# A change to a kernel

A Trainium2 kernel in Tile. Each change is traced through the code before it is run; then its result is given, and at the end why.

## The inputs

From the reference program:

~~~python
D_MODEL = 1024
BATCH = 1
SEQ = 1024
DEPTH = 2
DEC_BATCH = 8
DEC_SEQ = 16
PAST_LEN = 256
CHUNK = 64
Q_BLOCK = 128
D_POOL = D_MODEL // 2
POOL_WINDOWS = (2, 4, 8, 16)
N_POOL_GROUPS = 4
POOL_GROUP = D_POOL // N_POOL_GROUPS
POOL_HIST = max(POOL_WINDOWS) - 1
N_HEADS = 8
HEAD_DIM = 64
QK_DIM = 2 * HEAD_DIM
V_DIM = 2 * HEAD_DIM
Q_WIDTH = N_HEADS * QK_DIM
D_ATT = N_HEADS * V_DIM
ROPE_THETA = 10000.0
LN_EPS = 1e-5
RMS_EPS = 1e-5
ALPHA = (2 * DEPTH) ** 0.25
BETA = (8 * DEPTH) ** -0.25
IN_WIDTHS = (D_POOL, D_POOL, Q_WIDTH, Q_WIDTH, D_ATT, D_ATT, D_MODEL, D_MODEL)
IN_SPLITS = tuple(int(s) for s in np.cumsum(IN_WIDTHS)[:-1])
D_IN = sum(IN_WIDTHS)
kernel_name = "pool_diffattn_deepnorm_stream_step"
_drawn_inputs = setup_inputs
def setup_inputs(seed: int = 0) -> dict:
    key = jax.random.key(seed)
    ks = jax.random.split(key, 20)
    f32 = jnp.float32
    nrm = lambda k, shp: jax.random.normal(k, shp, f32)
    return {
        'x_prompt': nrm(ks[0], (BATCH, SEQ, D_MODEL)),
        'x_sample': nrm(ks[1], (DEC_BATCH, DEC_SEQ, D_MODEL)),
        'cache_k': nrm(ks[2], (DEPTH, DEC_BATCH, PAST_LEN, N_HEADS, QK_DIM)),
        'cache_v': nrm(ks[3], (DEPTH, DEC_BATCH, PAST_LEN, N_HEADS, V_DIM)),
        'state_pool': nrm(ks[4], (DEPTH, DEC_BATCH, POOL_HIST, D_POOL)),
        'ln_in_g': 1.0 + 0.02 * nrm(ks[5], (D_MODEL,)),
        'ln_in_b': 0.02 * nrm(ks[6], (D_MODEL,)),
        'w_in': nrm(ks[7], (DEPTH, D_MODEL, D_IN)) * D_MODEL ** -0.5,
        'w_pool': nrm(ks[8], (DEPTH, N_POOL_GROUPS, POOL_GROUP, POOL_GROUP)) * POOL_GROUP ** -0.5,
        'pool_scale': 1.0 + 0.02 * nrm(ks[9], (DEPTH, D_POOL)),
        'lambda_qk': 0.1 * nrm(ks[10], (DEPTH, 4, HEAD_DIM)),
        'subln_w': 1.0 + 0.02 * nrm(ks[11], (DEPTH, V_DIM)),
        'w_a': nrm(ks[12], (DEPTH, D_POOL, D_MODEL)) * (D_POOL ** -0.5) * BETA,
        'w_b': nrm(ks[13], (DEPTH, D_ATT, D_MODEL)) * (D_ATT ** -0.5) * BETA,
        'w_o': nrm(ks[14], (DEPTH, D_MODEL, D_MODEL)) * (D_MODEL ** -0.5) * BETA,
        'ln_g': 1.0 + 0.02 * nrm(ks[15], (DEPTH, D_MODEL)),
        'ln_b': 0.02 * nrm(ks[16], (DEPTH, D_MODEL)),
    }
def setup_inputs(seed=0):
    import zlib
    import numpy as np
    out = dict(_drawn_inputs(seed))
    spreads = {}
    factors = {'state_pool': 4.568,
     'ln_in_g': 2.679,
     'pool_scale': 23.392,
     'lambda_qk': 8.0,
     'subln_w': 54.395,
     'ln_in_b': 3.227}
    for name, (base, spread) in spreads.items():
        noise = np.random.default_rng([zlib.crc32(name.encode()), seed]).standard_normal(out[name].shape)
        drawn = base * np.exp(spread * noise) if base else spread * noise
        out[name] = __import__('jax').numpy.asarray(drawn.astype(out[name].dtype))
    for name, factor in factors.items():
        out[name] = (out[name] * factor).astype(out[name].dtype)
    return out
~~~

## The kernel

This version passes the check below. Parts that the changes do not touch are left out, as marked.

~~~python
import math
from contextlib import ExitStack
import numpy as np
import concourse.bass as bass
import concourse.tile as tile
from concourse import mybir
from concourse.masks import make_identity
from concourse._compat import with_exitstack
F32 = mybir.dt.float32
F32R = mybir.dt.float32r
AF = mybir.ActivationFunctionType
ALU = mybir.AluOpType
AX = mybir.AxisListType
P = 128
D = 1024
SEQ = 1024
DEPTH = 2
DB = 8
DS = 16
PAST = 256
T = SEQ + DB * DS
NT = T // P
NG = 3
GW = T // NG
H = 8
KD = D // P
HIST = 15
WINDOWS = (2, 4, 8, 16)
LN_EPS = 1e-5
RMS_EPS = 1e-5
ALPHA = (2 * DEPTH) ** 0.25
NEG = -1.0e30
U_PX, U_PG, U_Q, U_K, U_GA, U_GB, U_AG = 0, 4, 8, 16, 24, 32, 40
NU = 48
NB = 6
NW = 3
NS = 2
@with_exitstack
def trunk(ctx, tc, a):
    nc = tc.nc
    V, S, G, PE = nc.vector, nc.scalar, nc.gpsimd, nc.tensor
    dma = nc.sync.dma_start
    const = ctx.enter_context(tc.tile_pool(name="const", bufs=1))
    small = ctx.enter_context(tc.tile_pool(name="small", bufs=3))
    xp = ctx.enter_context(tc.tile_pool(name="xp", bufs=1))
    wp = ctx.enter_context(tc.tile_pool(name="wp", bufs=1))
    dram = ctx.enter_context(tc.tile_pool(name="dram", bufs=1, space=bass.MemoryType.DRAM))
    psum = ctx.enter_context(tc.tile_pool(name="psum", bufs=1, space=bass.MemoryType.PSUM))
    def dr(name, shape):
        return dram.tile(shape, F32, tag=name, name=name)
    def bank(tag):
        return psum.tile([P, 512], F32, tag=tag, name="ps_" + tag, bufs=2)
    turn = [0]
    def ps_any():
        turn[0] += 1
        return bank(("lin", "tr")[turn[0] % 2])
    def ps_two():
        return psum.tile([P, 2, 512], F32, tag="two", name="ps_two", bufs=2)
    pending = []
    def later(n, fn):
        pending.append([n, fn])
    def tick():
        due = []
        for e in pending:
            e[0] -= 1
            if e[0] <= 0:
                due.append(e)
        for e in due:
            pending.remove(e)
            e[1]()
    def flush():
        while pending:
            pending.pop(0)[1]()
    ident = const.tile([P, P], F32, name="ident")
    make_identity(nc, ident)
    mhalf = const.tile([P, 16], F32, name="mhalf")
    G.memset(mhalf, -0.5)
    cmask = const.tile([P, 2, P], F32, name="cmask")
    bdm = const.tile([P, 2], F32, name="bdm")
    sab = const.tile([P, 2], F32, name="sab")
    cfix = const.tile([P, 4, 16], F32, name="cfix")
    azt = const.tile([P, 2, 4, 64], F32, name="azt")
    G.memset(azt, 0.0)
    plan = []
    for l in range(DEPTH):
        for i in range(16):
            plan.append((a["wt"][l, U_Q + 2 * (i // 4) + (i % 2) + (U_K - U_Q if i % 4 >= 2 else 0)], KD, P))
        for u in range(2):
            for i in range(4):
                plan.append((a["wv"][l, u, i], 2, 512))
        for g in range(4):
            plan.append((a["wt"][l, U_PX + g], KD, P))
            plan.append((a["wt"][l, U_PG + g], KD, P))
        for d in range(KD):
            plan.append((a["wt"][l, U_GA + d], KD, P))
            plan.append((a["wa"][l, d], 4, P))
        for d in range(KD):
            plan.append((a["wt"][l, U_AG + d], KD, P))
        for d in range(KD):
            plan.append((a["wt"][l, U_GB + d], KD, P))
        for d in range(KD):
            plan.append((a["wb"][l, d], KD, P))
        for u in range(2):
            for i in range(4):
                plan.append((a["wo"][l, u, i], 2, 512))
    class Weights:
        def __init__(self):
            self.staged = {}
            self.ready = {}
            self.nload = 0
            self.nsplit = 0
            self.nfree = 0
            self.nget = 0
            self.lo_engine = V
            self.live = []
            self.limit = NB
        def load(self, upto):
            while self.nload < min(upto, len(plan), self.nsplit + NS):
                src, k, n = plan[self.nload]
                st = wp.tile([P, 1024], F32, tag="ws", name="ws", bufs=NS)
                dma(st[:, :k * n], src)
                self.staged[self.nload] = st
                self.nload += 1
        def fill(self):
            while self.nsplit < min(len(plan), self.nfree + self.limit):
                i = self.nsplit
                self.load(i + 1)
                _, k, n = plan[i]
                c = k * n
                st = self.staged.pop(i)
                if self.live.count(0) < NW:
                    self.live.append(0)
                    hi = wp.tile([P, 1024], F32R, tag="wh", name="wh", bufs=NW)
                    lo = wp.tile([P, 1024], F32R, tag="wl", name="wl", bufs=NW)
                else:
                    self.live.append(1)
                    hi = wp.tile([P, 1024], F32R, tag="fa", name="fa", bufs=NB - NW)
                    lo = wp.tile([P, 1024], F32R, tag="fb", name="fb", bufs=NB - NW)
                S.copy(hi[:, :c], st[:, :c])
                self.lo_engine.tensor_tensor(out=lo[:, :c], in0=st[:, :c], in1=hi[:, :c].bitcast(F32),
                                             op=ALU.subtract)
                self.ready[i] = (hi[:, :c].rearrange("p (k n) -> p k n", k=k),
                                 lo[:, :c].rearrange("p (k n) -> p k n", k=k))
                self.nsplit += 1
                later(1, lambda: self.load(len(plan)))
        def get(self):
            i = self.nget
            self.nget += 1
            return i, self.ready.pop(i)
        def free(self, n=1):
            self.nfree += n
            del self.live[:n]
            self.fill()
    W = Weights()
    def tmm_steps(ps, w, xh, xl, nk=KD):
        wh, wl = w
        for k in range(nk):
            yield lambda k=k: (
                PE.matmul(ps, wh[:, k, :], xh[:, k, :], start=(k == 0), stop=False),
                PE.matmul(ps, wh[:, k, :], xl[:, k, :], start=False, stop=False),
                PE.matmul(ps, wl[:, k, :], xh[:, k, :], start=False, stop=(k == nk - 1)))
    def tmm(*args, **kw):
        for f in tmm_steps(*args, **kw):
            f()
    def nmm(ps, pieces, lh, ll, kp=2):
        n = len(pieces)
        for i, (wh, wl) in enumerate(pieces):
            for j in range(kp):
                k = kp * i + j
                PE.matmul(ps, lh(k), wh[:, j, :], start=(k == 0), stop=False)
                PE.matmul(ps, lh(k), wl[:, j, :], start=False, stop=False)
                PE.matmul(ps, ll(k), wh[:, j, :], start=False, stop=(k == n * kp - 1))
    def x_slot(g, which):
        return xp.tile([P, KD, GW], F32R, tag=f"x{g}{which}", name=f"x{g}{which}")
    def to_T(xn, t, xT):
        g, o = divmod(t, 3)
        if xT[0][g] is None:
            xT[0][g] = x_slot(g, "h")
            xT[1][g] = x_slot(g, "l")
        ps = ps_two()
        for b in range(2):
            for j in range(4):
                k = 4 * b + j
                PE.transpose(ps[:, b, j * P:(j + 1) * P], xn[:, k * P:(k + 1) * P], ident)
            hi = xT[0][g][:, 4 * b:4 * b + 4, o * P:(o + 1) * P]
            lo = xT[1][g][:, 4 * b:4 * b + 4, o * P:(o + 1) * P]
            src = ps[:, b, :].rearrange("p (j t) -> p j t", j=4)
            S.copy(hi, src)
            V.tensor_tensor(out=lo, in0=src, in1=hi.bitcast(F32), op=ALU.subtract)
    def ln_scale(stats):
        mv = small.tile([P, 2], F32, tag="mv", name="mv")
        V.bn_aggr(out=mv, in_=stats)
        ve = small.tile([P, 1], F32, tag="ve", name="ve")
        V.tensor_scalar(out=ve, in0=mv[:, 1:2], scalar1=LN_EPS, scalar2=None, op0=ALU.add)
        rs = small.tile([P, 1], F32, tag="rs", name="rs")
        G.tensor_tensor(out=rs, in0=ve, in1=mhalf[:, 0:1], op=ALU.pow)
        return mv, rs
    def ln_norm(halves, mv, rs, pool, bufs):
        nm = small.tile([P, 1], F32, tag="nm", name="nm")
        V.scalar_tensor_tensor(out=nm, in0=mv[:, 0:1], scalar=-1.0, in1=rs, op0=ALU.mult, op1=ALU.mult)
        xn = pool.tile([P, D], F32, tag="xn", name="xn", bufs=bufs)
        for b in range(2):
            S.activation(out=xn[:, b * 512:(b + 1) * 512], in_=halves[b], func=AF.Identity, bias=nm, scale=rs)
        return xn
    def ln_affine(xn, gt, bt, eng):
        for b in range(2):
            c = slice(b * 512, (b + 1) * 512)
            eng[b].tensor_tensor(out=xn[:, c], in0=xn[:, c], in1=gt[:, c], op=ALU.mult)
            G.tensor_tensor(out=xn[:, c], in0=xn[:, c], in1=bt[:, c], op=ALU.add)
    def bcast(pool, src, tag):
        t = pool.tile([P, D], F32, tag=tag, name=tag)
        dma(t, src.to_broadcast([P, D]))
        return t
    x_d = [dr("x_d0", [T, D]), dr("x_d1", [T, D])]
    ctx.enter_context(tc.manual_schedule())
    def open_a1a(l):
        c = ctx.enter_context(ExitStack())
        return c, c.enter_context(tc.tile_pool(name=f"a1a_{l}", bufs=1, reuse_waits="tile"))
    opened = open_a1a(0)
    xT = ([None] * NG, [None] * NG)
    entry = ctx.enter_context(ExitStack())
    ep = entry.enter_context(tc.tile_pool(name="entry", bufs=1, side="right", reuse_waits="tile"))
    e_x, e_mv, e_xn = {}, {}, {}
    def e_load(t):
        if t < NT:
            e_x[t] = ep.tile([P, D], F32, tag="x", name="x", bufs=3)
            dma(e_x[t], a["x_prompt"][t * P:(t + 1) * P, :] if t < SEQ // P else a["x_sample"])
    for t in range(3):
        e_load(t)
    gt = bcast(ep, a["ln_in_g"], "gt")
    bt = bcast(ep, a["ln_in_b"], "bt")
    W.load(NS)
    dma(cmask, a["cmask"])
    dma(bdm, a["bdm"])
    dma(sab, a["sab"])
    dma(cfix, a["cfix"])
    def e_stats(t):
        x = e_x[t]
        st = small.tile([P, 2, 6], F32, tag="st", name="st")
        for b in range(2):
            V.bn_stats(out=st[:, b, :], in_=x[:, b * 512:(b + 1) * 512])
        e_mv[t] = ln_scale(st)
    def e_norm(t):
        x = e_x[t]
        e_xn[t] = ln_norm([x[:, :512], x[:, 512:]], *e_mv.pop(t), ep, 3)
        e_load(t + 3)
    def e_affine(t):
        ln_affine(e_xn[t], gt, bt, (V, V))
    def entry_steps():
        for n in range(NT + 3):
            if n < NT:
                e_stats(n)
            if 0 <= n - 1 < NT:
                e_norm(n - 1)
            if 0 <= n - 2 < NT:
                e_affine(n - 2)
            if n >= 3:
                dma(x_d[0][(n - 3) * P:(n - 2) * P, :], e_xn[n - 3])
                to_T(e_xn[n - 3], n - 3, xT)
                yield n - 3
    estep = entry_steps()
    def entry_upto(t):
        for r in estep:
            if r >= t:
                break
    tail = None
    for l in range(DEPTH):
        lam_init = 0.8 - 0.6 * math.exp(-0.3 * l)
        q_d = dr(f"q_d{l}", [2, 512, T])
        mt_d = dr(f"mt_d{l}", [KD, P, 2, T])
        g_d = dr(f"g_d{l}", [H, P, T])
        y_d = dr(f"y_d{l}", [H, P, T])
        kT = a["o_k"][l]
        v_o = a["o_v"][l]
        xh, xl = xT
        ap_ctx, ap = opened or open_a1a(l)
        opened = None
        cos = ap.tile([P, T], F32, name="cos")
        sin = ap.tile([P, T], F32, name="sin")
        def rope_chunk(hp, kind, w1, w2, g):
            sc = (0.125, 1.0)[kind]
            c0 = g * GW
            ps = ps_two()
            p1, p2 = ps[:, 0, :GW], ps[:, 1, :GW]
            tmm(p1, w1, xh[g], xl[g])
            tmm(p2, w2, xh[g], xl[g])
            cg, sg = cos[:, c0:c0 + GW], sin[:, c0:c0 + GW]
            tt = [ap.tile([P, GW], F32, tag=f"rt{j}", name=f"rt{j}", bufs=2) for j in range(4)]
            def evac():
                for j, (pp, cc) in enumerate(((p1, cg), (p1, sg), (p2, cg), (p2, sg))):
                    V.scalar_tensor_tensor(out=tt[j], in0=pp, scalar=sc, in1=cc, op0=ALU.mult, op1=ALU.mult)
                G.tensor_tensor(out=tt[0], in0=tt[0], in1=tt[3], op=ALU.subtract)
                G.tensor_tensor(out=tt[2], in0=tt[2], in1=tt[1], op=ALU.add)
                dst = q_d if kind == 0 else kT
                def store():
                    dma(dst[0, hp * P:(hp + 1) * P, c0:c0 + GW], tt[0])
                    dma(dst[1, hp * P:(hp + 1) * P, c0:c0 + GW], tt[2])
                later(1, store)
            return evac
        def rope_pair():
            return W.get()[1], W.get()[1]
        if l == 0:
            W.fill()
        pq, pk = rope_pair(), rope_pair()
        first = True
        for g, what in ((0, "qk"), (1, "qk"), (2, "qk")):
            if l == 0:
                entry_upto(3 * g + 2)
            if first:
                dma(cos, a["cos"])
                dma(sin, a["sin"])
                first = False
            for kind, pr in ((0, pq), (1, pk)):
                ev = rope_chunk(0, kind, *pr, g)
                if g == 2:
                    W.free(2)
                ev()
                tick()
        flush()
        if l == 0:
            entry.close()
        else:
            tail.close()
        for hp in range(1, H // 2):
            for kind in range(2):
                pr = rope_pair()
                for g in range(NG):
                    ev = rope_chunk(hp, kind, *pr, g)
                    if g == 2:
                        W.free(2)
                    ev()
                    tick()
        for u in range(2):
            pieces = [W.get()[1] for _ in range(4)]
            for t in range(NT):
                g, o = divmod(t, 3)
                ps = ps_any()
                nmm(ps, pieces, lambda k: xh[g][:, k, o * P:(o + 1) * P],
                    lambda k: xl[g][:, k, o * P:(o + 1) * P])
                if t == NT - 1:
                    W.free(4)
                vs = ap.tile([P, 512], F32, tag="vs", name="vs", bufs=2)
                S.copy(vs, ps)
                later(1, lambda t=t, u=u, vs=vs: dma(v_o[t * P:(t + 1) * P, u * 512:(u + 1) * 512], vs))
                tick()
        flush()
        ap_ctx.close()
        ap_ctx = ctx.enter_context(ExitStack())
        ap = ap_ctx.enter_context(tc.tile_pool(name=f"a1b_{l}", bufs=1, reuse_waits="tile"))
        lq = ap.tile([P, 4, 64], F32, tag="lq", name="lq")
        dma(lq.rearrange("p a b -> p (a b)"), a["lam"][l].to_broadcast([P, 256]))
        subc = small.tile([P, 1], F32, tag="subc", name="subc", bufs=2)
        dma(subc, a["subln"][l])
        psc = small.tile([P, 4], F32, tag="psc", name="psc", bufs=2)
        dma(psc, a["pscale"][l])
        yah = ap.tile([P, 4, T], F32R, name="yah")
        yal = ap.tile([P, 4, T], F32R, name="yal")
        nlam = small.tile([P, 1], F32, tag="nlam", name="nlam", bufs=2)
        sgn = small.tile([P, 1], F32, tag="sgn", name="sgn", bufs=2)
        def scalars():
            lpr = ap.tile([P, 2, 64], F32, tag="lpr", name="lpr")
            lqv = lq.rearrange("p (u v) b -> p u v b", v=2)
            V.tensor_tensor(out=lpr, in0=lqv[:, :, 0, :], in1=lqv[:, :, 1, :], op=ALU.mult)
            ls = small.tile([P, 2], F32, tag="ls", name="ls", bufs=1)
            V.tensor_reduce(out=ls, in_=lpr, axis=AX.X, op=ALU.add)
            le = small.tile([P, 2], F32, tag="le", name="le", bufs=1)
            S.activation(out=le, in_=ls, func=AF.Exp)
            lam = small.tile([P, 1], F32, tag="lamv", name="lamv", bufs=1)
            V.tensor_tensor(out=lam, in0=le[:, 0:1], in1=le[:, 1:2], op=ALU.subtract)
            V.tensor_scalar(out=nlam, in0=lam, scalar1=lam_init, scalar2=-1.0, op0=ALU.add, op1=ALU.mult)
            V.scalar_tensor_tensor(out=sgn, in0=nlam, scalar=sab[:, 1:2], in1=sab[:, 0:1], op0=ALU.mult,
                                   op1=ALU.add)
            V.tensor_scalar(out=subc, in0=subc, scalar1=0.5 * (1.0 - lam_init), scalar2=None, op0=ALU.mult)
            V.tensor_scalar(out=psc, in0=psc, scalar1=0.5, scalar2=None, op0=ALU.mult)
        later(1, scalars)
        UW = HIST + SEQ
        XW = UW + DB * (HIST + DS)
        def pool_mm(pg, pl, wpl, sg):
            for g in range(NG):
                c = slice(g * GW, (g + 1) * GW)
                ps = ps_any()
                PE.matmul(ps[:, :GW], wpl, pl[:, c], start=True, stop=True)
                V.scalar_tensor_tensor(out=sg[:, c], in0=ps[:, :GW], scalar=psc[:, pg:pg + 1], in1=sg[:, c],
                                       op0=ALU.mult, op1=ALU.mult)
                S.copy(yah[:, pg, c], sg[:, c])
                V.tensor_tensor(out=yal[:, pg, c], in0=sg[:, c], in1=yah[:, pg, c].bitcast(F32), op=ALU.subtract)
        todo_pool = None
        for pg in range(4):
            win = WINDOWS[pg]
            u = ap.tile([P, XW], F32, tag="u", name="u")
# ... lines 391 to 393 left out
            wpl = ap.tile([P, P], F32, tag="wpl", name="wpl", bufs=2)
            dma(wpl, a["wpool"][l, pg])
            w1 = W.get()[1]
            for g in range(NG):
                ps = ps_any()
                tmm(ps[:, :GW], w1, xh[g], xl[g])
                if g == 2:
                    W.free()
                n = GW if g < 2 else SEQ - 2 * GW
                S.copy(u[:, HIST + g * GW:HIST + g * GW + n], ps[:, :n])
                if g == 2:
                    S.copy(us[:, :, HIST:], ps[:, n:GW].rearrange("p (b s) -> p b s", b=DB))
                tick()
                if g == 1 and todo_pool:
                    pool_mm(*todo_pool)
            cur = u
            sh = 1
            while sh < win:
                nxt = ap.tile([P, XW], F32, tag=f"s{sh % 3}", name="sw")
# ... lines 413 to 416 left out
            sg = ap.tile([P, T], F32, tag="sg", name="sg")
            pl = ap.tile([P, T], F32, tag="pl", name="pl")
            w2 = W.get()[1]
            for g in range(NG):
                ps = ps_any()
                tmm(ps[:, :GW], w2, xh[g], xl[g])
                if g == 2:
                    W.free()
# ... lines 425 to 430 left out
            V.tensor_tensor(out=cur[:, HIST:HIST + win - 1], in0=cur[:, HIST:HIST + win - 1],
                            in1=cfix[:, pg, :win - 1], op=ALU.mult)
            V.scalar_tensor_tensor(out=pl[:, :SEQ], in0=cur[:, HIST:UW], scalar=1.0 / win, in1=u[:, HIST:UW],
                                   op0=ALU.mult, op1=ALU.subtract)
# ... lines 435 to 438 left out
        for d in range(KD):
            if d == 4:
                W.limit = NW
            w1 = W.get()[1]
            ths = []
            for g in range(NG):
                ps = ps_any()
                tmm(ps[:, :GW], w1, xh[g], xl[g])
                if g == 2:
                    W.free()
                th = ap.tile([P, GW], F32, tag="th", name="th", bufs=4)
                S.activation(out=th, in_=ps[:, :GW], func=AF.Tanh, scale=0.5)
                ths.append(th)
                tick()
                if d == 0 and g == 1:
                    pool_mm(*todo_pool)
            w2 = W.get()[1]
            for g in range(NG):
                c = slice(g * GW, (g + 1) * GW)
                ps = ps_any()
                tmm(ps[:, :GW], w2, yah[:, :, c], yal[:, :, c], nk=4)
                if g == 2:
                    W.free()
                V.scalar_tensor_tensor(out=ths[g], in0=ths[g], scalar=1.0, in1=ps[:, :GW], op0=ALU.add, op1=ALU.mult)
                later(2, lambda d=d, c=c, m=ths[g]: dma(mt_d[d, :, 1, c], m))
                tick()
        flush()
        ap_ctx.close()
        ap_ctx = ctx.enter_context(ExitStack())
        ap = ap_ctx.enter_context(tc.tile_pool(name=f"a2_{l}", bufs=1, reuse_waits="tile"))
        def st4():
            return ap.tile([P, 1024], F32, tag="st4", name="st4", bufs=2)
        def fx():
            return wp.tile([P, 1024], F32, tag="fa", name="fx", bufs=NB - NW)
        def filler():
            def unit_chunk(kind, d, w, g, free):
                ps = bank("lin")
                steps = list(tmm_steps(ps[:, :GW], w, xh[g], xl[g]))
                for i, f in enumerate(steps):
                    f()
                    if i < len(steps) - 1:
                        yield
                if free:
                    W.free()
                th = ap.tile([P, GW], F32, tag="th", name="th", bufs=3)
                S.activation(out=th, in_=ps[:, :GW], func=AF.Tanh, scale=0.5)
                c = slice(g * GW, (g + 1) * GW)
                if kind == 0:
                    V.scalar_tensor_tensor(out=th, in0=th, scalar=1.0, in1=ps[:, :GW], op0=ALU.add, op1=ALU.mult)
                dst = g_d[d, :, c] if kind == 0 else mt_d[d, :, 0, c]
                later(2, lambda: dma(dst, th))
                yield
            order = [(k, d) for k in range(2) for d in range(H)]
            tail = 3
            for kind, d in order[:-tail]:
                w = W.get()[1]
                for g in range(NG):
                    yield from unit_chunk(kind, d, w, g, g == NG - 1)
            ws = [(kind, d, W.get()[1]) for kind, d in order[-tail:]]
            for g in range(NG):
                for kind, d, w in ws:
                    yield from unit_chunk(kind, d, w, g, g == NG - 1)
                groups_done.append(g)
        groups_done = []
        heads = [dict() for _ in range(H + 1)]
        ITEMS = ["d", 0, 1, 2, 3, 4, 5, 6, 7]
        def prep_load(h, m):
            r0 = h * 64 + m * 32
            out = []
            for kind in range(2):
                stg = fx()
                src = q_d if kind == 0 else kT
                for dup in range(2):
                    for hf in range(2):
                        o = dup * 64 + hf * 32
                        dma(stg[o:o + 32, :], src[hf, r0:r0 + 32, :SEQ])
                out.append(stg)
            heads[h]["stg", m] = out
        def prep_split(h, m):
            def mk(name):
                if m == 0 and h % 2:
                    return wp.tile([P, SEQ], F32R, tag="fb", name=name, bufs=NB - NW)
                return ap.tile([P, SEQ], F32R, tag=f"{name}{m}", name=name)
            sq, sk = heads[h].pop(("stg", m))
            qs, kh, kl = mk("qs"), mk("kh"), mk("kl")
            S.copy(qs, sq)
            S.copy(kh, sk)
            V.tensor_tensor(out=qs[64:, :], in0=sq[64:, :], in1=qs[64:, :].bitcast(F32), op=ALU.subtract)
            (V if m else G).tensor_tensor(out=kl, in0=sk, in1=kh.bitcast(F32), op=ALU.subtract)
            heads[h][m] = (qs, kh, kl)
        def load_v(h, half):
            vt = ap.tile([P, 4, P], F32, tag="vt", name="vt", bufs=3)
            r = slice(half * 512, half * 512 + 512)
            dma(vt, v_o[r, h * P:(h + 1) * P].rearrange("(b p) v -> p b v", p=P))
            heads[h]["vt", half] = vt
        def load_dec(h):
            hd = heads[h]
            qn = ap.tile([P, P], F32, tag="qn", name="qn")
            kn = ap.tile([P, P], F32, tag="kn", name="kn")
# ... lines 538 to 540 left out
            vn = ap.tile([P, P], F32, tag="vn", name="vn")
            dma(vn, v_o[SEQ:, h * P:(h + 1) * P])
            hd["kc"] = []
            for g in range(2):
                kc = st4()
                dma(kc, a["ck"][l, h, :, 4 * g:4 * g + 4, :])
                hd["kc"].append(kc)
            hd["qkv"] = (qn, kn, vn)
        def mk_qz(h):
            qn = heads[h]["qkv"][0]
            qz = ap.tile([P, DB, 2, DS], F32, tag="qz", name="qz")
            for m in range(2):
                V.tensor_scalar(out=qz[:, :, m, :], in0=qn.rearrange("p (b s) -> p b s", b=DB),
                                scalar1=bdm[:, m:m + 1], scalar2=None, op0=ALU.mult)
            heads[h]["qz"] = qz
        def load_vc(h):
            heads[h]["vc"] = []
            for g in range(2):
                vc = fx()
                dma(vc, a["cv"][l, h, :, 4 * g:4 * g + 4, :])
                heads[h]["vc"].append(vc)
        def start_head(h):
            hd = heads[h]
            hd["osb"] = ap.tile([P, 9, P], F32, tag="osb", name="osb", bufs=2)
            hd["ss"] = small.tile([P, 9], F32, tag="ss", name="ss", bufs=2)
            hd["r1"] = small.tile([P, 9], F32, tag="r1", name="r1", bufs=2)
            G.memset(hd["r1"][:, 8:9], 1.0)
        def s1_tile(h, i):
            hd = heads[h]
            n = P * (i + 1)
            ql = slice(i * P, (i + 1) * P)
            ls_ = small.tile([P, 2], F32, tag="als", name="als", bufs=4)
            nm = small.tile([P, 2], F32, tag="anm", name="anm", bufs=4)
            if n <= 512:
                cw = max(n, 256)
                s = ps_two()
                for m in range(2):
                    qs, kh, kl = hd[m]
                    PE.matmul(s[:, m, :cw], qs[:, ql], kh[:, :cw], start=True, stop=False)
                    PE.matmul(s[:, m, :cw], qs[:, ql], kl[:, :cw], start=False, stop=True)
                V.memset(s[0:64, :, n - 64:n], NEG)
                V.tensor_reduce(out=nm, in_=s[:, :, :n], axis=AX.X, op=ALU.max, negate=True)
                p = ap.tile([P, 1024], F32, tag="p", name="p", bufs=3)
                pt = [p[:, m * 512:m * 512 + n] for m in range(2)]
# ... lines 585 to 587 left out
            else:
                c = n // 2
                pt, sps = [], []
                for m in range(2):
                    qs, kh, kl = hd[m]
                    s = ps_two()
                    for b in range(2):
                        kc = slice(b * c, b * c + c)
                        PE.matmul(s[:, b, :c], qs[:, ql], kh[:, kc], start=True, stop=False)
                        PE.matmul(s[:, b, :c], qs[:, ql], kl[:, kc], start=False, stop=True)
                    sps.append(s)
                for m in range(2):
                    s = sps[m]
                    V.memset(s[0:64, 1, c - 64:c], NEG)
                    V.tensor_reduce(out=nm[:, m:m + 1], in_=s[:, :, :c], axis=AX.XY, op=ALU.max, negate=True)
                    p = ap.tile([P, 1024], F32, tag="p", name="p", bufs=3)
                    S.activation(out=p[:, :n].rearrange("p (b c) -> p b c", b=2), in_=s[:, :, :c], func=AF.Exp,
                                 bias=nm[:, m:m + 1], accum_out=ls_[:, m:m + 1])
                    pt.append(p[:, :n])
            hd["P", i] = (pt, ls_)
        def mix_tile(h, i):
            hd = heads[h]
            pt, ls_ = hd["P", i]
            r2 = small.tile([P, 1], F32, tag="ar2", name="ar2")
            V.reciprocal(out=r2, in_=ls_[:, 1:2])
            cc = small.tile([P, 1], F32, tag="acc", name="acc")
            V.scalar_tensor_tensor(out=cc, in0=ls_[:, 0:1], scalar=nlam, in1=r2, op0=ALU.mult, op1=ALU.mult)
            V.scalar_tensor_tensor(out=pt[0], in0=pt[1], scalar=cc, in1=pt[0], op0=ALU.mult, op1=ALU.add)
            V.reciprocal(out=hd["r1"][:, i:i + 1], in_=ls_[:, 0:1])
        def s2a_tile(h, i):
# ... lines 618 to 620 left out
            for b0 in range(0, i + 1, 4):
                nn = min(4, i + 1 - b0)
                tr = bank("tr")
                for j in range(nn):
                    PE.transpose(tr[:, j * P:(j + 1) * P], p[:, (b0 + j) * P:(b0 + j + 1) * P], ident)
                at = ap.tile([P, 512], F32, tag="at", name="at", bufs=2)
                S.copy(at[:, :nn * P], tr[:, :nn * P])
                ats.append(at)
            hd["at", i] = ats
        def finish(hd, o_ps, i):
            V.tensor_copy(hd["osb"][:, i, :], o_ps)
            jk = ap.tile([P, P], mybir.dt.bfloat16, tag="jk", name="jk")
            S.activation(out=jk, in_=o_ps, func=AF.Square, accum_out=hd["ss"][:, i:i + 1])
        def s2b_tile(h, i):
            hd = heads[h]
            o_ps = bank("tr")[:, :P]
            for b in range(i + 1):
                PE.matmul(o_ps, hd["at", i][b // 4][:, (b % 4) * P:(b % 4 + 1) * P], hd["vt", b // 4][:, b % 4, :],
                          start=(b == 0), stop=(b == i))
            finish(hd, o_ps, i)
            del hd["P", i]
        def s1_dec(h):
            hd = heads[h]
            qn, kn, vn = hd["qkv"]
            qz = hd["qz"]
            sd = ps_two()
            for g in range(2):
                kc = hd["kc"][g]
                for j in range(4):
                    PE.matmul(sd[32 * j:32 * j + 32, g, :PAST],
                              qz[:, 4 * g + j].rearrange("p m s -> p (m s)"),
                              kc[:, j * PAST:(j + 1) * PAST], start=True, stop=True, tile_position=(0, 32 * j))
                PE.matmul(sd[:, g, PAST:PAST + P],
                          qz[:, 4 * g:4 * g + 4].rearrange("p b m s -> p (b m s)"), kn, start=True, stop=True)
            V.tensor_tensor(out=sd[:, :, PAST:PAST + P], in0=sd[:, :, PAST:PAST + P], in1=cmask, op=ALU.add)
            dnm = small.tile([P, 2], F32, tag="dnm", name="dnm")
            V.tensor_reduce(out=dnm, in_=sd[:, :, :PAST + P], axis=AX.X, op=ALU.max, negate=True)
            dls = small.tile([P, 2], F32, tag="dls", name="dls")
            pd = ap.tile([P, 1024], F32, tag="p", name="p", bufs=3)
# ... lines 660 to 664 left out
        def mix_dec(h):
            pdv, dls = heads[h]["pd"]
            rr = small.tile([P, 2], F32, tag="drc", name="drc")
            V.reciprocal(out=rr, in_=dls)
            V.tensor_scalar(out=rr, in0=rr, scalar1=sgn, scalar2=None, op0=ALU.mult)
            for g in range(2):
                V.tensor_scalar(out=pdv[:, g, :], in0=pdv[:, g, :], scalar1=rr[:, g:g + 1], scalar2=None,
                                op0=ALU.mult)
        def s2a_dec(h):
            pdv, _ = heads[h]["pd"]
            atl = ap.tile([P, DB * DS], F32, tag="atl", name="atl")
            heads[h]["atl"] = atl
            for g in range(2):
                tr = bank("tr")
                for j in range(3):
                    PE.transpose(tr[:, j * P:(j + 1) * P], pdv[:, g, j * P:(j + 1) * P], ident)
                tv = tr[:, :2 * P].rearrange("p (k u e m s) -> p k u e s m", k=2, u=2, e=2, m=2)
                for k in range(2):
# ... lines 683 to 688 left out
        def s2b_dec(h):
# ... lines 690 to 692 left out
            for uu in range(4):
                PE.matmul(o_ps[32 * uu:32 * uu + 32, :], atl[:, 32 * uu:32 * uu + 32], vn, start=True, stop=False,
                          tile_position=(0, 32 * uu))
            for k in range(2):
                for e in range(2):
                    for uu in range(4):
                        g, u = divmod(uu, 2)
                        vcv = hd["vc"][g].rearrange("p (j k v) -> p j k v", j=4, k=2)
                        PE.matmul(o_ps[32 * uu:32 * uu + 32, :],
                                  azt[:, k, uu, e * 32:e * 32 + 32], vcv[:, 2 * u + e, k, :],
                                  start=False, stop=(k == 1 and e == 1), tile_position=(0, 32 * uu))
            finish(hd, o_ps, 8)
        def post_a(h):
            hd = heads[h]
            r1, ss, osb = hd["r1"], hd["ss"], hd["osb"]
            f = small.tile([P, 9], F32, tag="wv_", name="wv_", bufs=2)
            V.tensor_tensor(out=f, in0=r1, in1=r1, op=ALU.mult)
            V.tensor_tensor(out=f, in0=f, in1=ss, op=ALU.mult)
            V.tensor_scalar(out=f, in0=f, scalar1=1.0 / P, scalar2=RMS_EPS, op0=ALU.mult, op1=ALU.add)
            G.tensor_tensor(out=f, in0=f, in1=mhalf[:, :9], op=ALU.pow)
            G.tensor_tensor(out=f, in0=f, in1=r1, op=ALU.mult)
            G.tensor_tensor(out=osb, in0=osb, in1=f.unsqueeze(2).to_broadcast([P, 9, P]), op=ALU.mult)
        def post_b(h, g, direct=False):
            osb = heads[h]["osb"]
            c = slice(g * GW, (g + 1) * GW)
            gsb = heads[h].pop(("gsb", g))
            tr = bank("tr")
            for j in range(3):
                PE.transpose(tr[:, j * P:(j + 1) * P], osb[:, 3 * g + j, :], ident)
            ysb = ap.tile([P, GW], F32, tag="th", name="ysb", bufs=3)
            V.scalar_tensor_tensor(out=ysb, in0=tr[:, :GW], scalar=subc, in1=gsb, op0=ALU.mult, op1=ALU.mult)
            if direct:
                y_hilo(h, g, ysb)
            else:
                dma(y_d[h, :, c], ysb)
        yh, yl = [None] * NG, [None] * NG
        yst = {}
        def g_load(h, g):
            t = ap.tile([P, GW], F32, tag="gsb", name="gsb", bufs=2)
            dma(t, g_d[h, :, g * GW:(g + 1) * GW])
            heads[h]["gsb", g] = t
        def y_load(h, n, g):
            t = fx()
            tv = t[:, :n * GW].rearrange("p (a t) -> p a t", a=n)
            dma(tv, y_d[h:h + n, :, g * GW:(g + 1) * GW].rearrange("h p t -> p h t"))
            yst[h, g] = (tv, n)
        def y_hilo(h, g, src, n=1):
            if yh[g] is None:
                yh[g] = x_slot(g, "h")
                yl[g] = x_slot(g, "l")
            hi, lo = yh[g][:, h:h + n, :], yl[g][:, h:h + n, :]
            if n == 1:
                hi, lo = yh[g][:, h, :], yl[g][:, h, :]
            S.copy(hi, src)
            V.tensor_tensor(out=lo, in0=src, in1=hi.bitcast(F32), op=ALU.subtract)
        def y_split(h, g):
            tv, n = yst.pop((h, g))
            y_hilo(h, g, tv, n) if n > 1 else y_hilo(h, g, tv[:, 0])
        STEPS = [(3, 3), (1, 1), (1, 1), (1, 1), (2, 2), (2, 2, 2), (3, 3), (3, 5), (3, 6)]
        posted = []
        def attention():
            def s2a(h, i):
                s2a_dec(h) if i == "d" else s2a_tile(h, i)
            def s2b(h, i):
                s2b_dec(h) if i == "d" else s2b_tile(h, i)
            def mix(h, i):
                mix_dec(h) if i == "d" else mix_tile(h, i)
# ... lines 760 to 836 left out
        def y_step():
            if ylive and ylive[0][2] <= 0:
                h, g, _ = ylive.pop(0)
                y_split(h, g)
            for e in ylive:
                e[2] -= 1
            if ytodo and len(ylive) < 3:
                (h, n), g = ytodo[0]
                if g in groups_done and h + n - 1 in posted and len(posted) >= H - 1:
                    ytodo.pop(0)
                    y_load(h, n, g)
                    ylive.append([h, g, 2])
        fil = filler()
        att = attention()
        W.lo_engine = G
        W.limit = NW
# ... lines 853 to 863 left out
        W.lo_engine = V
        W.limit = NB
# ... lines 866 to 884 left out
        cp = tail.enter_context(tc.tile_pool(name=f"cp_{l}", bufs=1, side="right", reuse_waits="tile"))
        zb = cp.tile([P, 3, 512], F32, name="zb")
        stats = cp.tile([P, NT, 2, 6], F32, name="stats")
        bc_ctx = ctx.enter_context(ExitStack())
        bp = bc_ctx.enter_context(tc.tile_pool(name=f"bc_{l}", bufs=1, reuse_waits="tile"))
        mg = bp.tile([P, KD, T], F32, name="mg")
        b_ctx = bc_ctx.enter_context(ExitStack())
        ap = b_ctx.enter_context(tc.tile_pool(name=f"b_{l}", bufs=1, reuse_waits="tile"))
        chunks = [(d, g) for d in range(KD) for g in range(NG)]
        gates = {}
        def g_load_(n):
            if n < len(chunks):
                d, g = chunks[n]
                t = ap.tile([P, 2, GW], F32, tag="mt", name="mt", bufs=3)
                dma(t, mt_d[d, :, :, g * GW:(g + 1) * GW])
                gates[n] = t
# ... lines 901 to 921 left out
        ap = c_ctx.enter_context(tc.tile_pool(name=f"c_{l}", bufs=1, reuse_waits="tile"))
        last = l == DEPTH - 1
        xT = ([None] * NG, [None] * NG)
        dst = a["o_y"] if last else x_d[1]
        za = xp.tile([P, 6, 512], F32, tag="x2h", name="za")
        cs = [(u, t) for u in range(2) for t in range(NT)]
        zs, ms, mvs, xns = {}, {}, {}, {}
        def z_load(n):
            if n < len(cs):
                u, t = cs[n]
                z = (za[:, t, :] if t < 6 else zb[:, t - 6, :]) if u == 0 else \
                    cp.tile([P, 512], F32, tag="z1", name="z1", bufs=2)
                dma(z, x_d[l][t * P:(t + 1) * P, u * 512:(u + 1) * 512])
                zs[u, t] = z
        def m_split(n):
            if n < len(cs):
                u, t = cs[n]
                out = []
                for kk in range(2):
                    h_ = ap.tile([P, 4, P], F32R, tag="mh", name="mh", bufs=3)
                    l_ = ap.tile([P, 4, P], F32R, tag="ml", name="ml", bufs=2)
# ... lines 943 to 948 left out
        def norm_step(t):
            xns[t] = ln_norm([zs.pop((0, t)), zs.pop((1, t))], *mvs.pop(t), cp, 2)
        def affine_step(t):
            ln_affine(xns[t], gt, bt, (V, G))
            later(1, lambda: dma(dst[t * P:(t + 1) * P, :], xns[t]))
        def t_step(t):
            if not last:
                to_T(xns[t], t, xT)
        z_load(0)
        gt = bcast(cp, a["ln_g"][l], "gt")
        bt = bcast(cp, a["ln_b"][l], "bt")
# ... lines 960 to 997 left out
    def cols(c0, n):
        return w_in[..., c0:c0 + n]
    def tiles(w):
        n = w.shape[-1] // P
        return w.reshape(DEPTH, KD, P, n, P).transpose(0, 3, 2, 1, 4)
    def rope_tiles(w):
        w = w.reshape(DEPTH, KD, P, 4, 2, 2, 2, 32)
        return w.transpose(0, 3, 6, 2, 1, 4, 5, 7).reshape(DEPTH, 8, P, KD, P)
    def nat(w):
        w = w.reshape(DEPTH, 4, 2, P, 2, 512)
        return f(w.transpose(0, 4, 1, 3, 2, 5)).reshape(DEPTH, 2, 4, P, 1024)
# ... lines 1009 to 1023 left out
    st = np.asarray(inp["state_pool"]).reshape(DEPTH, DB, HIST, 4, P)
# ... lines 1025 to 1035 left out
def _constants():
    half = 32
    inv = np.float32(10000.0) ** (-np.arange(half, dtype=np.float32) / np.float32(half))
    pos = np.concatenate([np.arange(SEQ), np.tile(PAST + np.arange(DS), DB)]).astype(np.float32)
    ang = (pos[None, :] * inv.astype(np.float32)[:, None]).astype(np.float32)
    r = {}
    r["cos"] = np.tile(np.cos(ang).astype(np.float32), (4, 1))
    r["sin"] = np.tile(np.sin(ang).astype(np.float32), (4, 1))
# ... lines 1044 to 1059 left out
_OUTS = {
# ... lines 1061 to 1066 left out
def kernel(**inputs):
# ... lines 1068 to 1072 left out
    for n, arr in arrays.items():
        aps[n] = nc.dram_tensor(n, arr.shape, mybir.dt.from_np(arr.dtype), kind="ExternalInput").ap()
    for n, shape in _OUTS.items():
        aps[n] = nc.dram_tensor(n, shape, F32, kind="ExternalOutput").ap()
# ... lines 1077 to 1092 left out
~~~

## The check

Each version is built for the chip and then run in the instruction-level simulator with its race detector on. The run must end, and the outputs must be finite and agree with the reference within bounds. A version can fail by a data race, a semaphore race, a deadlock, NaN or inf, wrong values, a read of memory that it has not written, or a refusal by the build. The simulator fills memory that was never written with NaN and refuses most reads of bytes that still belong to an earlier tile. Tile gives a tile its slot at its first write; tiles of one tag take their slots in the order in which the code first writes them, while other ready work may be reordered; a deadlock over slots is found when the kernel is built.

## Change 1, to the kernel above

~~~diff
--- before.py
+++ after.py
@@ -121,8 +121,8 @@
                 dma(st[:, :k * n], src)
                 self.staged[self.nload] = st
                 self.nload += 1
-        def fill(self):
-            while self.nsplit < min(len(plan), self.nfree + self.limit):
+        def fill(self, upto=1 << 30):
+            while self.nsplit < min(len(plan), self.nfree + self.limit, upto):
                 i = self.nsplit
                 self.load(i + 1)
                 _, k, n = plan[i]
@@ -172,19 +172,20 @@
                 PE.matmul(ps, ll(k), wh[:, j, :], start=False, stop=(k == n * kp - 1))
     def x_slot(g, which):
         return xp.tile([P, KD, GW], F32R, tag=f"x{g}{which}", name=f"x{g}{which}")
-    def to_T(xn, t, xT):
+    def to_T(xn, t, xT, one=None):
         g, o = divmod(t, 3)
         if xT[0][g] is None:
             xT[0][g] = x_slot(g, "h")
             xT[1][g] = x_slot(g, "l")
-        ps = ps_two()
+        two = None if one else ps_two()
         for b in range(2):
+            ps = one() if one else two[:, b, :]
             for j in range(4):
                 k = 4 * b + j
-                PE.transpose(ps[:, b, j * P:(j + 1) * P], xn[:, k * P:(k + 1) * P], ident)
+                PE.transpose(ps[:, j * P:(j + 1) * P], xn[:, k * P:(k + 1) * P], ident)
             hi = xT[0][g][:, 4 * b:4 * b + 4, o * P:(o + 1) * P]
             lo = xT[1][g][:, 4 * b:4 * b + 4, o * P:(o + 1) * P]
-            src = ps[:, b, :].rearrange("p (j t) -> p j t", j=4)
+            src = ps.rearrange("p (j t) -> p j t", j=4)
             S.copy(hi, src)
             V.tensor_tensor(out=lo, in0=src, in1=hi.bitcast(F32), op=ALU.subtract)
     def ln_scale(stats):
@@ -225,44 +226,58 @@
         if t < NT:
             e_x[t] = ep.tile([P, D], F32, tag="x", name="x", bufs=3)
             dma(e_x[t], a["x_prompt"][t * P:(t + 1) * P, :] if t < SEQ // P else a["x_sample"])
+    gt = ep.tile([P, D], F32, name="gt")
+    bt = ep.tile([P, D], F32, name="bt")
+    dma(gt[0:1, :], a["ln_in_g"])
+    dma(bt[0:1, :], a["ln_in_b"])
     for t in range(3):
         e_load(t)
-    gt = bcast(ep, a["ln_in_g"], "gt")
-    bt = bcast(ep, a["ln_in_b"], "bt")
+    ones = ep.tile([1, P], F32, name="ones")
+    G.memset(ones, 1.0)
     W.load(NS)
-    dma(cmask, a["cmask"])
-    dma(bdm, a["bdm"])
-    dma(sab, a["sab"])
-    dma(cfix, a["cfix"])
-    def e_stats(t):
+    def e_norm(t):
         x = e_x[t]
         st = small.tile([P, 2, 6], F32, tag="st", name="st")
         for b in range(2):
             V.bn_stats(out=st[:, b, :], in_=x[:, b * 512:(b + 1) * 512])
-        e_mv[t] = ln_scale(st)
-    def e_norm(t):
-        x = e_x[t]
-        e_xn[t] = ln_norm([x[:, :512], x[:, 512:]], *e_mv.pop(t), ep, 3)
-        e_load(t + 3)
+        e_xn[t] = ln_norm([x[:, :512], x[:, 512:]], *ln_scale(st), ep, 6)
     def e_affine(t):
         ln_affine(e_xn[t], gt, bt, (V, V))
-    def entry_steps():
-        for n in range(NT + 3):
+    def e_turn(t):
+        to_T(e_xn[t], t, xT, ps_any)
+        later(1, lambda: dma(x_d[0][t * P:(t + 1) * P, :], e_xn[t]))
+    e_norm(0)
+    for dst in (gt, bt):
+        for b in range(2):
+            ps = ps_any()
+            c = slice(b * 512, (b + 1) * 512)
+            PE.matmul(ps, ones, dst[0:1, c], start=True, stop=True)
+            S.copy(dst[:, c], ps)
+    e_norm(1)
+    e_affine(0)
+    e_load(3)
+    e_norm(2)
+    e_affine(1)
+    e_load(4)
+    e_turn(0)
+    e_affine(2)
+    e_load(5)
+    e_turn(1)
+    W.fill(1)
+    e_turn(2)
+    W.fill(2)
+    def entry_rest():
+        for n in range(3, NT + 2):
             if n < NT:
-                e_stats(n)
-            if 0 <= n - 1 < NT:
-                e_norm(n - 1)
-            if 0 <= n - 2 < NT:
-                e_affine(n - 2)
-            if n >= 3:
-                dma(x_d[0][(n - 3) * P:(n - 2) * P, :], e_xn[n - 3])
-                to_T(e_xn[n - 3], n - 3, xT)
-                yield n - 3
-    estep = entry_steps()
-    def entry_upto(t):
-        for r in estep:
-            if r >= t:
-                break
+                e_norm(n)
+                e_load(n + 3)
+            if 3 <= n - 1 < NT:
+                e_affine(n - 1)
+            if n - 2 >= 3:
+                e_turn(n - 2)
+            yield
+    estep = entry_rest()
+    next(estep)
     tail = None
     for l in range(DEPTH):
         lam_init = 0.8 - 0.6 * math.exp(-0.3 * l)
@@ -277,12 +292,14 @@
         opened = None
         cos = ap.tile([P, T], F32, name="cos")
         sin = ap.tile([P, T], F32, name="sin")
-        def rope_chunk(hp, kind, w1, w2, g):
+        def rope_chunk(hp, kind, w1, w2, g, between=None):
             sc = (0.125, 1.0)[kind]
             c0 = g * GW
             ps = ps_two()
             p1, p2 = ps[:, 0, :GW], ps[:, 1, :GW]
             tmm(p1, w1, xh[g], xl[g])
+            if between:
+                between()
             tmm(p2, w2, xh[g], xl[g])
             cg, sg = cos[:, c0:c0 + GW], sin[:, c0:c0 + GW]
             tt = [ap.tile([P, GW], F32, tag=f"rt{j}", name=f"rt{j}", bufs=2) for j in range(4)]
@@ -299,23 +316,35 @@
             return evac
         def rope_pair():
             return W.get()[1], W.get()[1]
-        if l == 0:
-            W.fill()
-        pq, pk = rope_pair(), rope_pair()
-        first = True
-        for g, what in ((0, "qk"), (1, "qk"), (2, "qk")):
-            if l == 0:
-                entry_upto(3 * g + 2)
-            if first:
-                dma(cos, a["cos"])
-                dma(sin, a["sin"])
-                first = False
-            for kind, pr in ((0, pq), (1, pk)):
-                ev = rope_chunk(0, kind, *pr, g)
+        def rope_table(g):
+            c = slice(g * GW, (g + 1) * GW)
+            dma(cos[:, c], a["cos"][:, c])
+            dma(sin[:, c], a["sin"][:, c])
+        rope_table(0)
+        prs = [rope_pair()]
+        for g in range(NG):
+            for kind in range(2):
+                if kind == 1 and g == 0:
+                    if l == 0:
+                        W.fill(4)
+                    prs.append(rope_pair())
+                pr = prs[kind]
+                between = (lambda: next(estep, None)) if l == 0 else None
+                ev = rope_chunk(0, kind, *pr, g, between)
+                if between:
+                    between()
                 if g == 2:
                     W.free(2)
                 ev()
                 tick()
+                if kind == 0 and g + 1 < NG:
+                    rope_table(g + 1)
+            if l == 0 and g == 1:
+                W.fill()
+                dma(cmask, a["cmask"])
+                dma(bdm, a["bdm"])
+                dma(sab, a["sab"])
+                dma(cfix, a["cfix"])
         flush()
         if l == 0:
             entry.close()
~~~

### Trace

1. The hunks in order:
   - `fill` gains `upto`; it touches tags ws, wh, wl, fa, fb.
   - `to_T` gains `one`, so a half can go to a `lin` or `tr` bank instead of tag `two`.
   - The entry code fills `gt` and `bt` through a DMA to row 0, a matmul with `ones` [1,128], and `S.copy`. Tag xn goes from 3 to 6 bufs. Three tiles run up front and `entry_rest` does the rest. The x_d store moves to `later(1, ...)`.
   - `rope_chunk` gains `between`.
   - The first rope loop loads cos and sin per group, gets the second pair later, fills in stages, and takes the constant DMAs.

2. Space while entry and a1a are open, per partition.
   - xp: six slots of 8*384*4 = 12288, so 73728. wp: 2+3+3+3+3 = 14 tiles of 4096, so 57344.
   - a1a: cos and sin 9216, rt0 to rt3 8*1536 = 12288, vs 4096, so 25600.
   - entry: x 12288, xn 24576, gt and bt 8192, ones 512, so 45568.
   - const: 512+64+1024+32+32+256+2048 = 3968. small, with 32-byte padding over the printed tags: about 2048.
   - The total is 208256 against about 208 KiB, which leaves about 4,600. Only a large tag hidden in the left-out lines would break this. PSUM stays at lin 2, tr 2 and two 2x2, which is 8 banks.

3. Are the broadcast operands legal? `PE.matmul(ps, ones, dst[0:1, c], start=True, stop=True)` has K=1, M=128, N=512, all F32, and the output fills exactly one 2 KiB bank. Both operands start at partition 0. Row 0 is written by `dma(gt[0:1, :], a["ln_in_g"])`, and `ones` by `G.memset`. `S.copy(dst[:, c], ps)` then overwrites row 0 of the same columns; it needs the product, so it follows the matmul that read them. Half b=1 reads other columns. ScalarE may read PSUM and write SBUF. The product is 1.0 times the value, so every partition gets g. The DRAM shape is set in the unseen `_layout`; the old `src.to_broadcast([P, D])` suits a [1, D] source. Nothing fails here.

4. Entry order. `e_norm(0)` reads x0. gt and bt are complete before `e_affine(0)`. Affines 0, 1, 2 precede turns 0, 1, 2. Loads: `e_load(3)` reuses x0's slot after `e_norm(0)`, `e_load(4)` follows `e_norm(1)`, and `e_load(5)` follows `e_norm(2)`. Every reader of the old x tile is already in program order, so no slot cycle exists.

5. `entry_rest`, n = 3..10.
   - n=3 (the bare `next`): norm 3, load 6.
   - n=4: norm 4, load 7, affine 3. n=5: norm 5, load 8, affine 4, turn 3.
   - n=6: norm 6, affine 5, turn 4. n=7: norm 7, affine 6, turn 5.
   - n=8: norm 8, affine 7, turn 6. n=9: affine 8, turn 7. n=10: turn 8.
   - Each tile meets norm, affine and turn in that order, and `e_load(9)` is skipped by `if t < NT`.

6. Is group g of x complete before its matmuls? Each chunk calls `between` twice. The two g=0 chunks make four calls, n=4..7, giving turns 3, 4, 5. The g=1 chunks make n=8, 9 in the first and n=10 inside the second, giving turns 6, 7, 8. So group 1 is whole before g=1 and group 2 before g=2. `xh, xl = xT` binds the same lists that `to_T` fills, and `xh[g]` is looked up per call. Surplus calls meet `next(estep, None)` and do nothing.

7. Could norm 6 claim xn slot 0 before the deferred store of tile 0 is issued? The turns 0..2 stores are pending from the preamble. The first `tick()` ends chunk (g=0, kind 0), after n=4 and n=5, and issues stores 0, 1, 2 and 3. Norm 6 occurs at n=6, inside the following chunk. Norms 7 and 8 need tiles 1 and 2, whose stores were issued at that same tick. Norm 5 takes the sixth slot and waits for nothing. Six buffers are exactly enough. The `t` in the lambda is `e_turn`'s own argument. Store 8 is issued by the tick after chunk (1,1), well before `entry.close()`.

8. Weights.
   - `W.load(NS)` stages 0 and 1. `fill(1)` and `fill(2)` split them into wh/wl, and `rope_pair()` takes both.
   - The first tick loads 2 and 3 (nload < nsplit+2 = 4) into ws slots whose splits are already issued. `W.fill(4)` splits 2 (wh) and 3 (fa) before the second `rope_pair()`.
   - After g=1, `W.fill()` splits 4 and 5 into fa; live is [0,0,0,1,1,1], as the limit of 6 gives.
   - At g=2, kind 0 frees two after its last matmuls, so splits 6 and 7 claim wh slots 0 and 1, which have no later reader.
   - In layer 1 the second pair is taken later without any free between, so the indices are unchanged.

9. PSUM with `between`. Matmuls of p1 end with stop=True before the transposes, and p2 starts afterwards with start=True in its own bank. Transposes use `lin` and `tr` tiles, so no clearing of written bits touches p1 or p2; the Trainium skill's PSUM page limits such clearing to the bank holding the output. Only one `two` tile awaits its evac at a time. Each half-turn tile is read by S and V within `to_T`, so rotation can always go on.

10. Tables and constants. `rope_table(0)` precedes the first chunk. Tables 1 and 2 are issued after kind 0 of groups 0 and 1, ahead of evac on those columns. The issuing sequencer waits in order on SP: load 6 waits for norm 3, which waits for load 3, queued earlier, so no cycle forms. Does anything read cmask, bdm, sab or cfix before the DMAs after g=1? The printed first users are `scalars`, pool mixing and the decode steps, all later. The later rebindings of `gt`, `bt`, `dst` and `xT` happen after the generator is spent.

11. Weighing. The riskiest access is norm 6's write into the xn slot of tile 0; the `tick()` after the first chunk issues the store first, and Tile then orders the two. What remains is the space margin of about 4,600 bytes and the unseen shape of `ln_in_g`. The forecast is a pass.

Verdict before the run: it passes the check (chance of passing: 88 in 100).

### Result

The version passed the check.

## Why change 1 passed

A near version deadlocked:

~~~text
DeadlockException: Deadlock detected!
Tile xn_430 (needed by I-431, InstActivation from kernel.py::204) is waiting for a slot of tag 'xn' (without tag= or offset=, a tile's tag is its name) of pool 'entry' (bufs=6); all of that tag's slots are held by xn_134, xn_148, xn_166, xn_258, xn_307, xn_361.
If the tiles on a line above must be live at the same time, raise bufs= for their tag or give some of them another tag.
  line 1102, in kernel: with tile.TileContext(nc) as tc:
~~~

From that version to this one (the hunks that bear on the fault; 2 others are left out):

~~~diff
--- before.py
+++ after.py
@@ -252,20 +246,25 @@
     def e_turn(t):
         to_T(e_xn[t], t, xT, ps_any)
-        later(4, lambda: dma(x_d[0][t * P:(t + 1) * P, :], e_xn[t]))
+        later(1, lambda: dma(x_d[0][t * P:(t + 1) * P, :], e_xn[t]))
     e_norm(0)
+    for dst in (gt, bt):
+        for b in range(2):
+            ps = ps_any()
+            c = slice(b * 512, (b + 1) * 512)
+            PE.matmul(ps, ones, dst[0:1, c], start=True, stop=True)
+            S.copy(dst[:, c], ps)
     e_norm(1)
     e_affine(0)
+    e_load(3)
     e_norm(2)
     e_affine(1)
+    e_load(4)
     e_turn(0)
     e_affine(2)
+    e_load(5)
+    e_turn(1)
+    W.fill(1)
+    e_turn(2)
     W.fill(2)
-    e_load(3)
-    W.fill(3)
-    e_turn(1)
-    e_turn(2)
-    e_load(4)
-    W.fill(4)
-    e_load(5)
     def entry_rest():
         for n in range(3, NT + 2):
~~~

The tightest place is tag xn with `bufs=6`. Norms 0 to 3 run before the first rope chunk. The two `between` calls of chunk g=0, kind 0 (n=4 and n=5) run norms 4 and 5, so all six slots are taken. Norm 6 comes in the next chunk and needs tile 0's slot, whose last reader is the store to `x_d[0]`.

In this version `e_turn` defers that store with `later(1, ...)`. The `tick()` that ends the first chunk therefore issues stores 0, 1, 2 and 3, ahead of norm 6. Norms 7 and 8 reuse the slots of tiles 1 and 2, whose stores came at that same tick. Each later turn's store is likewise issued at the end of the chunk that made it, and no later tile wants its slot.

The near version had `later(4, ...)`. Only one tick precedes norm 6, so tile 0's store would come only after the fourth chunk, behind the activation that needs its slot. The message says that: I-431, an InstActivation, wants xn_430, and six xn tiles hold every slot. That xn_430 is tile 6 and xn_134 tile 0 is likely, from the count.

The deciding rule comes from the stated rules and the message: a tile gets its slot at its first write, tiles of one tag are first written in code order, and a wait on a release that can only come behind the waiting write is a deadlock found at build. `ctx.enter_context(tc.manual_schedule())` stands in the code; its effect is not printed.

The trace in hindsight. Step 7 decided it: it named norm 6 against tile 0's deferred store, found the closing `tick()`, and counted six buffers as exactly enough. The near run supports that count, since it stops with six holders.

Recounting steps 2, 5, 6 and 8 gives the same numbers: 208256 bytes with about 4,600 spare, turns 3 to 8 at n=5 to n=10, and splits 4 and 5 into fa.

The pass settles the doubts of step 2 about space and of step 3 about the unseen shape of `ln_in_g`, both of which touched left-out lines. It settles them for the build and the simulator only; the chip is not run.

To carry over. When a change defers a tile's last reader by a number of ticks, count the tiles of that tag first written before that tick arrives, and compare the count with `bufs`.
